# A change to a kernel

A Trainium2 kernel in raw Bass. Each change is traced through the code before it is run; then its result is given, and at the end why.

## The inputs

From the reference program:

~~~python
D_MODEL = 1024
BATCH = 1
SEQ = 512
DEPTH = 1
N_MIXERS = 2
POOL_EXPAND = 2
D_POOL = POOL_EXPAND * D_MODEL
POOL_WINDOWS = (2, 4, 8, 16)
N_POOL_GROUPS = len(POOL_WINDOWS)
POOL_GROUP = D_POOL // N_POOL_GROUPS
HEAD_DIM = 64
N_HEADS = D_MODEL // HEAD_DIM
N_KV = 4
HPG = N_HEADS // N_KV
D_ATT = N_HEADS * HEAD_DIM
D_KV = N_KV * HEAD_DIM
N_BRANCH = 3
CMP_BLOCK = 32
CMP_STRIDE = 16
CMP_HIDDEN = 4 * HEAD_DIM
SEL_BLOCK = 64
SEL_TOPN = 8
WINDOW = 256
Q_BLOCK = 64
NSA_SPLITS = (D_ATT, D_KV, D_KV, D_KV, D_KV, D_KV, D_KV, D_ATT, N_BRANCH * N_HEADS)
NSA_VALUE_SLOTS = (2, 4, 6)
D_NSA_IN = sum(NSA_SPLITS)
N_POOL_LAYERS = (DEPTH + N_MIXERS - 1) // N_MIXERS
N_NSA_LAYERS = DEPTH // N_MIXERS
DN_ALPHA = (2.0 * DEPTH) ** 0.25
DN_BETA = (8.0 * DEPTH) ** -0.25
LN_EPS = 1e-5
NEG_INF = -1e30
FORCE_SCORE = 1e9
CHUNK = 64
MIX_WIDTH = D_MODEL
CONV_W = MIX_WIDTH // 2
LRU_W = MIX_WIDTH - CONV_W
N_CONV_HEADS = 8
N_LRU_HEADS = 8
CONV_HD = CONV_W // N_CONV_HEADS
def setup_inputs(seed=0):
    out = dict(first_inputs(seed))
    for name, value in second_inputs(seed + 1).items():
        if name != "x":
            out[name + "_2"] = value
    return out
def setup_inputs(seed=0):
    import zlib
    import numpy as np
    out = dict(_drawn_inputs(seed))
    spreads = {}
    factors = {'pool_scale': 8.0,
     'norm1_g_2': 5.534,
     'conv_b_b_2': 3.409,
     'b_r_2': 21.672,
     'b_i_2': 8.0,
     'gn_a_2': 52.439,
     'gn_b_2': 59.463,
     'norm2_g_2': 25.721,
     'final_g_2': 25.55}
    for name, (base, spread) in spreads.items():
        noise = np.random.default_rng([zlib.crc32(name.encode()), seed]).standard_normal(out[name].shape)
        drawn = base * np.exp(spread * noise) if base else spread * noise
        out[name] = __import__('jax').numpy.asarray(drawn.astype(out[name].dtype))
    for name, factor in factors.items():
        out[name] = (out[name] * factor).astype(out[name].dtype)
    return out
~~~

## The kernel

This version passes the check below. Parts that the changes do not touch are left out, as marked.

~~~python
import concourse.bass as bass
from concourse import mybir
from contextlib import ExitStack
P = 128
T = 512
NT = T // P
DM = 1024
KD = DM // P
WINDOWS = (2, 4, 8, 16)
NG = len(WINDOWS)
GC = 4
PAD = 16
NKP = NG * GC
# ... lines 14 to 20 stand in the diff
TOPK = 16
NKEYS = 128
DKH = 64
RING = 8
STEPS = NT * HEADS
# ... lines 26 to 31 left out
C_CONVA, C_CONVB = 24, 36
# ... lines 33 to 39 stand in the diff
            return ctx.enter_context(nc.sbuf_tensor(name, shape, dt))
        def sem(name):
            return ctx.enter_context(nc.semaphore(name))
        xres = sb("xres", [P, NT, DM])
        ada = sb("ada", [P, 6, DM])
        lnw = sb("lnw", [P, 2, DM])
# ... lines 46 to 48 left out
        pars = sb("pars", [P, NPAR])
        cact = sb("cact", [P, KD])
        invcnt = sb("invcnt", [P, PAD])
        stats = sb("stats", [P, 16])
# ... lines 53 to 103 stand in the diff
        topv = sb("topv", [P, 2, TOPK])
        topi = sb("topi", [P, 2, TOPK], u32)
        topf = sb("topf", [P, 2, TOPK])
# ... lines 107 to 109 left out
        abf = sb("abf", [P, TOPK, 2])
        iota16 = sb("iota16", [P, TOPK])
        top1 = sb("top1", [P, 1])
# ... lines 113 to 129 stand in the diff
        grp_mm = sem("grp_mm")
        yin_ready = sem("yin_ready")
        acc_ready = sem("acc_ready")
        acc_mm = sem("acc_mm")
# ... lines 134 to 144 stand in the diff
            sem, ("xr_copied", "gg_ready", "gc_copied", "sig_ready", "sq_ready"))
        cx_ready, yb_ready, ya_ready, yT_ready = map(sem, ("cx_ready", "yb_ready", "ya_ready", "yT_ready"))
# ... lines 147 to 151 left out
        y2_mm, y2_read, h2_ready, h2_tr, h2T_ready = map(
            sem, ("y2_mm", "y2_read", "h2_ready", "h2_tr", "h2T_ready"))
        q_mm, q_copied, score_mm, score_ready = map(sem, ("q_mm", "q_copied", "score_mm", "score_ready"))
# ... lines 155 to 158 left out
        cur_ready, best_ready, exp_ready, idx_ready = map(sem, ("cur_ready", "best_ready", "exp_ready", "idx_ready"))
        dots_done, gelu_done, diag_ready = map(sem, ("dots_done", "gelu_done", "diag_ready"))
# ... lines 161 to 163 left out
        def row_on_all(row):
# ... lines 165 to 174 stand in the diff
                sp.dma_start(adaring[:, b % ADA_RING, :, :].rearrange("p k f -> p (k f)"),
                             w_ada[b, :, :]).then_inc(ada_arr[b % ADA_RING], 16)
            def load_grp(g):
# ... lines 178 to 241 stand in the diff
                sp.wait_ge(out_ready, t + 1)
                sp.dma_start(out[bass.ds(t * P, P), :], outb).then_inc(out_stored, 16)
                sp.wait_ge(out_stored, 16 * t + 16)
                sp.sem_inc(outb_free, 1)
        @block.gpsimd
        def _(pool):
# ... lines 248 to 251 left out
            nc.gpsimd.iota(invcnt[:, :], pattern=[[1, PAD]], base=1, channel_multiplier=0,
                           allow_small_or_imprecise_dtypes=True).then_inc(consts, 1)
# ... lines 254 to 262 stand in the diff
                    pool.sem_inc(pool_go, 1)
                    for n in range(TOPK):
                        pool.wait_ge(slot_free, 2 * TOPK * i + TOPK * e + n + 1)
                        pool.sem_inc(pool_go, 1)
                        nc.gpsimd.indirect_dma_start(
                            ring[:, n % RING, :], None, experts,
                            bass.IndirectOffsetOnAxis(ap=idx[:, e, n:n + 1], axis=0)).then_inc(arr[n % RING], 16)
# ... lines 270 to 278 stand in the diff
                def ada_sum(i):
                    pe.wait_ge(acc_ready, ADA_PER_G * g + i + 1)
                    if i < GC:
                        pe.wait_ge(z_ready, GC * g + i + 1)
                    else:
                        pe.wait_ge(ada_added, ADA_PER_G * g + i - 1)
                    bank = GC + i if i < GC else GC + i - 2
# ... lines 286 to 301 stand in the diff
                        ada_sum(4)
                        ada_sum(5)
                pe.wait_ge(m_ready, GC * g + GC)
                pe.wait_ge(grp_arr, 16 * g + 16)
                for d in range(GC):
                    for c in range(GC):
                        last = mm(ps[d][:, :], lhsT=wgrp[:, c, d * P:(d + 1) * P], rhs=pooled[:, c, :],
                                  start=(c == 0), stop=(c == GC - 1))
# ... lines 310 to 323 stand in the diff
                    bank = ps[t] if k < 4 else ps[4 + t]
                    last = nc.tensor.transpose(bank[:, (k % 4) * P:(k % 4 + 1) * P],
                                               h1tmp[:, t % 2, k * P:(k + 1) * P], ident[:, :])
                last.then_inc(h1_tr, 1)
            def head_means(n):
                pe.wait_ge(sq_ready, n + 1)
                if n:
# ... lines 331 to 353 stand in the diff
                        mm(ps[5][:, :], lhsT=bdr[:, j, :], rhs=cx[:, 0:T], start=True, stop=True).then_inc(gates_mm, 1)
                        mm(ps[6][:, :], lhsT=bdi[:, j, :], rhs=cx[:, 0:T], start=True, stop=True).then_inc(gates_mm, 1)
            head_means(2 * NJ - 2)
            head_means(2 * NJ - 1)
            pe.wait_ge(yT_ready, 2 * NJ)
            pe.wait_ge(wout2_in, 16)
# ... lines 360 to 413 left out
            with pe.Fori(0, NT, 1) as t:
# ... lines 415 to 417 left out
                with pe.Fori(0, HEADS // 2, 1) as i:
                    for e in range(2):
                        for n in range(TOPK):
                            pe.wait_ge(diag_ready, t * (HEADS * TOPK) + i * (2 * TOPK) + TOPK * e + n + 1)
                            for half in range(2):
                                last = mm(ps[half][:, :], lhsT=diag[:, n % RING, :],
                                          rhs=ring[:, n % RING, DM + half * T:DM + (half + 1) * T],
                                          start=False, stop=False)
                            last.then_inc(slot_free, 1)
                for half in range(2):
                    last = mm(ps[half][:, :].rearrange("p (a b) -> p a b", a=4), lhsT=zeros, rhs=zero_rows, start=False, stop=True)
# ... lines 429 to 434 stand in the diff
            nc.scalar.activation(lscr[:, 0, :], lscr[:, 0, :], ACT.Exp, scale=-1.0).then_inc(lam_exp, 1)
            act.wait_ge(lam_one, 2)
            nc.scalar.activation(lscr[:, 0, :], lscr[:, 0, :], ACT.Ln).then_inc(lam_ln, 1)
# ... lines 438 to 452 stand in the diff
            for t in range(NT + 1):
                if t < NT:
                    root(13, 2 * t + 1)
                    root(14, 2 * t + 2)
# ... lines 457 to 464 stand in the diff
                act.wait_ge(norm_mm, n + 1)
# ... lines 466 to 484 stand in the diff
                                         bias=pars[:, bias + j:bias + j + 1]).then_inc(sig_ready, 1)
# ... lines 486 to 493 stand in the diff
                nc.scalar.activation(sqb[:, 0:T], gg[:, 0:T], ACT.Square).then_inc(sq_ready, 1)
# ... lines 495 to 502 left out
            def copy_h2T(t):
                act.wait_ge(h2_tr, t + 1)
                for b in range(2):
                    dst = lnw if b == 0 else ada
                    nc.scalar.copy(dst[:, 0:2, :].rearrange("p a (k f) -> p (a k) f", k=2)[:, :, t * P:(t + 1) * P],
# ... lines 508 to 515 stand in the diff
            act.wait_ge(h2_ready, NT)
            for h in range(HEADS + 1):
                if h < HEADS:
                    act.wait_ge(q_mm, h + 1)
# ... lines 520 to 527 stand in the diff
                copy_h2T(t)
            for h in range(HEADS + 1):
                if h < HEADS:
                    act.wait_ge(q_mm, HEADS + h + 1)
                    nc.scalar.copy(qT[:, h % 2, P:T], ps[2 + h % 2][:, 0:T - P]).then_inc(q_copied, 1)
# ... lines 533 to 536 left out
            with act.Fori(0, NT, 1) as t:
                with act.Fori(0, HEADS // 2, 1) as i:
# ... lines 539 to 545 stand in the diff
                                                 dots[:, e, BATCH * b:BATCH * (b + 1)], ACT.Gelu).then_inc(gelu_done, 1)
                            if b == 3:
                                act.wait_ge(best_ready, step + 2)
                                nc.scalar.activation(best[:, :], best[:, :], ACT.Exp,
                                                     accum_out=esum[:, :]).then_inc(exp_ready, 1)
                root(14, 3 * NT + 1 + t)
# ... lines 552 to 557 stand in the diff
            nc.vector.memset(headmean[:, :], 0.0)
# ... lines 559 to 576 left out
            tt(lrate[:, :], lscr[:, 0, :], lscr[:, 1, :], ALU.add)
# ... lines 578 to 584 stand in the diff
                    dve.wait_ge(acc_mm, b - 1)
                dst = adaacc[:, b % 2, :]
                for k in range(KD):
                    w = adaring[:, b % ADA_RING, k, :]
                    if k == 0:
                        last = ts(dst, w, cact[:, 0:1], None, ALU.mult)
                    else:
                        dve.drain()
                        last = stt(dst, w, cact[:, k:k + 1], dst, ALU.mult, ALU.add)
                last.then_inc(acc_ready, 1)
                dve.wait_ge(acc_ready, b + 1)
                dve.sem_inc(ada_used, 1)
            def ada_add(b):
                dve.wait_ge(acc_mm, b + 1)
                q, c = b // 4, (b % 4) * ADA_W
# ... lines 600 to 605 stand in the diff
                    dve.drain()
                    last = stt(dst, dst, 1.0, ntmp[:, c:c + ADA_W], ALU.add, ALU.mult)
                last.then_inc(ada_added, 1)
            def window(g, s):
                w = WINDOWS[g]
                dve.wait_ge(u_ready, GC * g + s + 1)
                src, shift = upad[:, s, :], 1
# ... lines 613 to 649 left out
            def rms_scale(src, junk, col, nth):
# ... lines 651 to 654 left out
                ts(stats[:, col:col + 1], stats[:, col:col + 1], 1.0 / DM, EPS, ALU.mult, ALU.add).then_inc(var_ready, 1)
# ... lines 656 to 665 stand in the diff
                    stt(row[:, c], row[:, c], ALPHA, ps[4 * half + t][:, :], ALU.mult, ALU.add)
                    dve.drain()
                    nc.vector.bn_stats(stats[:, 6 * half:6 * half + 6], row[:, c])
# ... lines 669 to 680 left out
                if t >= 2:
                    dve.wait_ge(h1_tr, t - 1)
                rms_scale(row, h1, 14, 2 * t + 2)
# ... lines 684 to 689 stand in the diff
            dve.sem_inc(pads2, 1)
            def par(col, j):
                return pars[:, col + j:col + j + 1]
# ... lines 693 to 699 left out
            for j in range(NJ):
# ... lines 701 to 721 left out
                dve.drain()
# ... lines 723 to 729 stand in the diff
                w = C_CONVA + 3 * j
                ca = ya[:, 0:T]
                ts(ca, vp[:, 0:T], pars[:, w:w + 1], None, ALU.mult)
# ... lines 733 to 738 left out
                nc.vector.tensor_tensor_scan(h, a, u, 0.0, ALU.mult, ALU.add)
# ... lines 740 to 746 stand in the diff
            for t in range(NT):
                dve.wait_ge(y2_mm, 2 * t + 2)
                row, hrow = xres[:, t, :], h2[:, t, :]
                dve.drain()
                for half in range(2):
                    c = slice(half * T, (half + 1) * T)
                    last = tt(xtmp[:, c], ps[2 * t + half][:, :], ada[:, 2, c], ALU.mult)
# ... lines 754 to 761 left out
            def choose(part, to):
# ... lines 763 to 794 left out
                if part == 4:
# ... lines 796 to 802 left out
                    nc.vector.tensor_copy(idx[:, to, :], idxf).then_inc(idx_ready, 1)
                if part == 5:
                    nc.vector.reciprocal(esum[:, :], esum[:, :])
# ... lines 806 to 817 stand in the diff
            dve.sem_inc(vconsts, 1)
            dve.sem_inc(outb_free, 1)
            dve.wait_ge(fing_in, 16)
            slots = {0: [0], 1: [1], 2: [2], 3: [3, 4], 5: [5]}
            with dve.Fori(0, NT, 1) as t:
                nc.vector.tensor_copy(h2cur, h2[:, t, :])
                dve.drain()
                with dve.Fori(0, HEADS // 2, 1) as i:
                    for e in range(2):
                        step = t * HEADS + i * 2 + e
                        for b in range(TOPK // BATCH):
                            for n in range(BATCH * b, BATCH * (b + 1)):
                                dve.wait_ge(arr[n % RING], step * (16 * TOPK // RING) + 16 * (n // RING + 1))
                                urow = ring[:, n % RING, 0:DM]
                                nc.vector.tensor_tensor_reduce(
# ... lines 833 to 839 stand in the diff
                                dve.sem_inc(vec_go, 1)
                            for part in slots.get(b, ()):
                                choose(part, 1 - e)
                            dve.wait_ge(gelu_done, step * (TOPK // BATCH) + b + 1)
# ... lines 844 to 857 left out
def kernel(**inputs):
# ... lines 859 to 867 left out
    w_in = a["pool_w_in"][0].reshape(KD, P, 2, NG, GC, P)
    w_in = w_in.transpose(3, 2, 4, 1, 0, 5).reshape(NG, 2 * GC, P, DM)
    w_in2 = a["w_in_2"][0].reshape(KD, P, 5, NJ, P)
    w_in2 = w_in2[:, :, [3, 4, 1, 2, 0]].transpose(3, 2, 1, 0, 4).reshape(NJ, 5, P, DM)
    w_ada = a["w_ada_2"][0].reshape(KD, P, NADA, ADA_W).transpose(2, 1, 0, 3).reshape(NADA, P, KD * ADA_W)
    arrays = {
        "x": a["x"][0],
        "xT": a["x"][0].T,
        "par": np.concatenate([
            channels(a["c_2"]), channels(a["pool_scale"]), channels(a["conv_a_w_2"][0]),
            channels(a["conv_b_w_2"][0]), channels(a["conv_b_b_2"]), channels(a["b_r_2"].reshape(1, -1)),
            channels(a["b_i_2"].reshape(1, -1)), channels(a["lru_lambda_2"].reshape(1, -1)), channels(a["gn_a_2"]),
            channels(a["gn_b_2"])], axis=1),
# ... lines 881 to 887 stand in the diff
        "w_r": a["w_r_2"][0].reshape(NJ, 2, 64, 64).transpose(1, 2, 0, 3),
        "w_i": a["w_i_2"][0].reshape(NJ, 2, 64, 64).transpose(1, 2, 0, 3),
# ... lines 890 to 905 left out
~~~

## The check

Each version is built for the chip and then run in the instruction-level simulator with its race detector on. The run must end, and the outputs must be finite and agree with the reference within bounds. A version can fail by a data race, a semaphore race, a deadlock, NaN or inf, wrong values, a read of memory that it has not written, or a refusal by the build. The simulator fills memory that was never written with NaN and refuses most reads of bytes that still belong to an earlier tile.

## Change 1, to the kernel above

~~~diff
--- before.py
+++ after.py
@@ -14,7 +14,11 @@
 ADA_W = 256
 ADA_PER_G = 6
 NADA = NG * ADA_PER_G
-ADA_RING = 4
+ADA_RING = 2
+RAW = 3
+NIN = NG * 8
+NWO = 16
+NRES = 4
 NJ = 4
 XR, GR, GCT, XA, GB = range(5)
 HEADS = 8
@@ -33,7 +37,7 @@
 C_CBB, C_BR, C_BI, C_LAM, C_GNA, C_GNB, NPAR = 52, 56, 60, 64, 68, 72, 76
 def mixers_and_peer(nc, x, xT, par, ln_g, ln_b, w_in, w_grp, w_out, w_ada, b_ada, norm1, w_in2,
                     w_r, w_i, w_out2, norm2, w_q, keysT, experts, final_g, out):
-    f32, u32 = mybir.dt.float32, mybir.dt.uint32
+    f32, u32, f32r = mybir.dt.float32, mybir.dt.uint32, mybir.dt.float32r
     ALU, ACT, AX = mybir.AluOpType, mybir.ActivationFunctionType, mybir.AxisListType
     with ExitStack() as ctx:
         def sb(name, shape, dt=f32):
@@ -53,51 +57,61 @@
         lrate = sb("lrate", [P, NJ])
         lscr = sb("lscr", [P, 2, NJ])
         KB = 256
-        arena = sb("arena", [P, 156 * KB + 128])
+        ARENA = (nc.sbuf_base + 31) // 32 * 32
+        arena = sb("arena", [P, 156 * KB])
         def view(kb, n):
             at = int(kb * KB)
             return arena[:, at:at + n]
-        xT_s = view(0, KD * T).rearrange("p (k t) -> p k t", k=KD)
-        upad = view(16, GC * (PAD + T)).rearrange("p (c t) -> p c t", c=GC)
-        wa = view(24.25, PAD + T)
-        wb = view(26.3125, PAD + T)
-        pooled = view(28.375, GC * T).rearrange("p (c t) -> p c t", c=GC)
-        zs = view(36.375, GC * T).rearrange("p (c t) -> p c t", c=GC)
-        wgrp = view(44.375, GC * T).rearrange("p (c d) -> p c d", c=GC)
-        inring = view(52.375, 8 * DM).rearrange("p (s k f) -> p s k f", s=8, k=KD)
-        adaring = view(84.375, ADA_RING * KD * ADA_W).rearrange("p (r k f) -> p r k f", r=ADA_RING, k=KD)
-        yin = view(116.375, NKP * T).rearrange("p (c t) -> p c t", c=NKP)
-        adaacc = view(148.375, 2 * ADA_W).rearrange("p (a f) -> p a f", a=2)
-        ntmp = view(150.375, DM)
-        wout0 = view(84.375, NKP * T).rearrange("p (k f) -> p k f", k=NKP)
-        wout1 = view(52.375, NKP * T).rearrange("p (k f) -> p k f", k=NKP)
-        h1tmp = view(36.375, 2 * DM).rearrange("p (a f) -> p a f", a=2)
-        h1T = view(0, KD * T).rearrange("p (k t) -> p k t", k=KD)
-        in2 = view(16, 5 * DM).rearrange("p (s k f) -> p s k f", s=5, k=KD)
-        yT = view(36.375, 2 * NJ * T).rearrange("p (k t) -> p k t", k=2 * NJ)
-        wout2 = view(52.375, KD * DM).rearrange("p (k f) -> p k f", k=KD)
-        wq = view(84.375, KD * DM).rearrange("p (k f) -> p k f", k=KD)
-        tmp = [view(116.375 + 2.015625 * i, T + 4) for i in range(15)]
+        def parts(name, kb, slots, n):
+            t = nc.alloc_sbuf_tensor_at(name, [P, slots, 2, n], f32r, offset=ARENA + int(kb * 1024))
+            return t
+        xT_hl = parts("xT_hl", 0, KD, T)
+        raw = view(32, RAW * DM).rearrange("p (r f) -> p r f", r=RAW)
+        w_hl = parts("w_hl", 44, 2, DM)
+        adaring = view(60, ADA_RING * KD * ADA_W).rearrange("p (r k f) -> p r k f", r=ADA_RING, k=KD)
+        upad = view(76, GC * (PAD + T)).rearrange("p (c t) -> p c t", c=GC)
+        wa = view(84.25, PAD + T)
+        wb = view(86.3125, PAD + T)
+        pooled = view(88.375, GC * T).rearrange("p (c t) -> p c t", c=GC)
+        zs = view(96.375, GC * T).rearrange("p (c t) -> p c t", c=GC)
+        wgrp = view(104.375, GC * T).rearrange("p (c d) -> p c d", c=GC)
+        adaacc = view(112.375, 2 * ADA_W).rearrange("p (a f) -> p a f", a=2)
+        ntmp = view(114.375, DM)
+        xT_s = view(124, KD * T).rearrange("p (k t) -> p k t", k=KD)
+        yin = view(124, NKP * T).rearrange("p (c t) -> p c t", c=NKP)
+        yin_hi = nc.alloc_sbuf_tensor_at("yin_hi", [P, NKP, T], f32r, offset=ARENA)
+        yin_lo = nc.alloc_sbuf_tensor_at("yin_lo", [P, NKP, T], f32r, offset=ARENA + 124 * 1024)
+        wres_hl = parts("wres_hl", 60, NRES, DM)
+        h1tmp = view(96.375, 2 * DM).rearrange("p (a f) -> p a f", a=2)
+        h1T_hl = parts("h1T_hl", 0, KD, T)
+        wout2 = view(60, KD * DM).rearrange("p (k f) -> p k f", k=KD)
+        yT = view(92, 2 * NJ * T).rearrange("p (k t) -> p k t", k=2 * NJ)
+        tmp = [view(108 + 2.015625 * i, T + 4) for i in range(15)]
         xrp, cx, rt, iu, den, aa, om, hh, gg, gcs, vp, ya, sqa, sqb, rn = tmp
-        bdr = view(148.375, NJ * P).rearrange("p (j f) -> p j f", j=NJ)
-        bdi = view(150.375, NJ * P).rearrange("p (j f) -> p j f", j=NJ)
-        keys = view(152.375, HEADS * NKEYS).rearrange("p (h n) -> p h n", h=HEADS)
-        xtmp = view(116.375, DM)
-        h2 = view(0, NT * DM).rearrange("p (t f) -> p t f", t=NT)
-        ring = view(16, RING * 2 * DM).rearrange("p (r f) -> p r f", r=RING)
-        scores = view(116.375, (STEPS + 1) * 2 * NKEYS).rearrange("p (s n) -> p s n", s=STEPS + 1)
-        diag = view(84.375, RING * P).rearrange("p (r f) -> p r f", r=RING)
-        outb = view(88.375, DM)
-        zeros = view(92.375, P)
-        cur = view(80.0, 2 * NKEYS).rearrange("p (c n) -> p c n", c=2)
-        cand = view(81.0, TOPK * TOPK).rearrange("p (a b) -> p a b", a=TOPK)
-        hot = view(82.0, TOPK * 2 * TOPK).rearrange("p (k c a) -> p k c a", k=TOPK, c=2)
-        rest = view(149.5, 2 * NKEYS)
-        gate, dots, acts = (view(151.5 + 0.125 * i, 2 * TOPK).rearrange("p (e n) -> p e n", e=2) for i in range(3))
-        idxf = view(151.875, TOPK)
+        bdr = view(140, NJ * P).rearrange("p (j f) -> p j f", j=NJ)
+        bdi = view(142, NJ * P).rearrange("p (j f) -> p j f", j=NJ)
+        xtmp = view(124, DM)
+        wq = view(0, KD * DM).rearrange("p (k f) -> p k f", k=KD)
+        h2 = view(108, NT * DM).rearrange("p (t f) -> p t f", t=NT)
+        ring = view(32, RING * 2 * DM).rearrange("p (r f) -> p r f", r=RING)
+        scores = view(124, STEPS * 2 * NKEYS).rearrange("p (s n) -> p s n", s=STEPS)
+        cur = view(96, 2 * NKEYS).rearrange("p (c n) -> p c n", c=2)
+        cand = view(97, TOPK * TOPK).rearrange("p (a b) -> p a b", a=TOPK)
+        hot = view(98, TOPK * 2 * TOPK).rearrange("p (k c a) -> p k c a", k=TOPK, c=2)
+        rest = view(100, 2 * NKEYS)
+        keys = view(102, HEADS * NKEYS).rearrange("p (h n) -> p h n", h=HEADS)
+        diag = view(0, RING * P).rearrange("p (r f) -> p r f", r=RING)
+        outb = view(4, DM)
+        zeros = view(8, P)
+        gate, dots, acts = (view(106 + 0.125 * i, 2 * TOPK).rearrange("p (e n) -> p e n", e=2) for i in range(3))
+        idxf = view(106.5, TOPK)
         h2cur = ada[:, 2, :]
         qT = ada[:, 4, :].rearrange("p (a t) -> p a t", a=2)
         fing = ada[:, 3, :]
+        def hl_of(n):
+            if NIN + NWO - NRES <= n < NIN + NWO:
+                return wres_hl[:, n - (NIN + NWO - NRES), :, :]
+            return w_hl[:, n % 2, :, :]
         def h2T_of(k):
             return lnw[:, k // 2, (k % 2) * T:(k % 2 + 1) * T] if k < 4 else \
                 ada[:, (k - 4) // 2, (k % 2) * T:(k % 2 + 1) * T]
@@ -113,17 +127,20 @@
         esum = sb("esum", [P, 1])
         idx = sb("idx", [P, 2, TOPK], u32)
         ps = [ctx.enter_context(nc.psum_tensor(f"ps{i}", [P, T], f32)) for i in range(8)]
-        par_in, xT_in, bada_in, x_in, ln_in = map(sem, ("par_in", "xT_in", "bada_in", "x_in", "ln_in"))
-        in_arr = [sem(f"in_arr{s}") for s in range(8)]
+        par_in, bada_in, x_in, ln_in = map(sem, ("par_in", "bada_in", "x_in", "ln_in"))
+        xT_in = [sem(f"xT_in{i}") for i in range(KD // 2)]
+        raw_arr = [sem(f"raw_arr{r}") for r in range(RAW)]
+        hi_ready, lo_ready = sem("hi_ready"), sem("lo_ready")
+        w_mm = sem("w_mm")
+        x_hi, x_lo = sem("x_hi"), sem("x_lo")
+        yin_hi_ready, yin_lo_ready = sem("yin_hi_ready"), sem("yin_lo_ready")
+        h1_hi, h1_lo = sem("h1_hi"), sem("h1_lo")
         grp_arr, ntmp_in = sem("grp_arr"), sem("ntmp_in")
         ada_arr = [sem(f"ada_arr{r}") for r in range(ADA_RING)]
-        wout_arr = [sem(f"wout_arr{i}") for i in range(4)]
-        in2_arr = [sem(f"in2_arr{s}") for s in range(5)]
         bd_in, keys_in, wout2_in, wq_in, fing_in = map(sem, ("bd_in", "keys_in", "wout2_in", "wq_in", "fing_in"))
         consts = sem("consts")
         vconsts = sem("vconsts")
         cact_ready = sem("cact_ready")
-        in_mm = sem("in_mm")
         u_ready = sem("u_ready")
         z_ready = sem("z_ready")
         m_ready = sem("m_ready")
@@ -134,11 +151,10 @@
         ada_used = sem("ada_used")
         ada_added = sem("ada_added")
         yout_mm = sem("yout_mm")
-        h1_ready, h1_tr, h1T_ready = sem("h1_ready"), sem("h1_tr"), sem("h1T_ready")
+        h1_ready, h1_tr = sem("h1_ready"), sem("h1_tr")
         lam_exp, lam_one, lam_ln, lrate_ready = map(sem, ("lam_exp", "lam_one", "lam_ln", "lrate_ready"))
         bd_zero = sem("bd_zero")
         pads2 = sem("pads2")
-        in2_mm = sem("in2_mm")
         gates_mm = sem("gates_mm")
         norm_mm = sem("norm_mm")
         xr_copied, gg_ready, gc_copied, sig_ready, sq_ready = map(
@@ -165,10 +181,16 @@
             return row.rearrange("(a n) -> a n", a=1).to_broadcast([P, DM])
         @block.sync
         def _(sp):
-            def load_in(g, s):
-                if g:
-                    sp.wait_ge(in_mm, 8 * (g - 1) + s + 1)
-                sp.dma_start(inring[:, s, :, :].rearrange("p k f -> p (k f)"), w_in[g, s, :, :]).then_inc(in_arr[s], 16)
+            def load_chunk(n):
+                if n >= RAW:
+                    sp.wait_ge(lo_ready, n - RAW + 1)
+                if n < NIN:
+                    src = w_in[n // 8, n % 8, :, :]
+                elif n < NIN + NWO:
+                    src = w_out[n - NIN, :, :]
+                else:
+                    src = w_in2[(n - NIN - NWO) // 5, (n - NIN - NWO) % 5, :, :]
+                sp.dma_start(raw[:, n % RAW, :], src).then_inc(raw_arr[n % RAW], 16)
             def load_ada(b):
                 if b >= ADA_RING:
                     sp.wait_ge(ada_used, b - ADA_RING + 1)
@@ -178,64 +200,53 @@
                 if g:
                     sp.wait_ge(grp_mm, GC * g)
                 sp.dma_start(wgrp.rearrange("p c d -> p (c d)"), w_grp[g, :, :]).then_inc(grp_arr, 16)
-            sp.dma_start(pars[:, :], par).then_inc(par_in, 16)
-            load_in(0, 0)
             for k in range(0, KD, 2):
-                sp.dma_start(xT_s[:, k:k + 2, :], xT[k * P:(k + 2) * P, :].rearrange("(k p) t -> p k t", p=P)).then_inc(xT_in, 16)
-            load_in(0, 1)
+                sp.dma_start(xT_s[:, k:k + 2, :], xT[k * P:(k + 2) * P, :].rearrange("(k p) t -> p k t", p=P)).then_inc(xT_in[k // 2], 16)
+                if k == 0:
+                    load_chunk(0)
+                    sp.dma_start(pars[:, :], par).then_inc(par_in, 16)
+            load_chunk(1)
             load_ada(0)
-            load_in(0, 2)
-            load_in(0, 3)
-            for b in range(1, ADA_RING):
-                load_ada(b)
-            for s in range(4, 8):
-                load_in(0, s)
-            load_grp(0)
+            load_chunk(2)
+            load_ada(1)
             for n in range(6):
-                sp.dma_start(ada[:, n, :], row_on_all(b_ada[n * DM:(n + 1) * DM])).then_inc(bada_in, 16)
-            sp.dma_start(ntmp, row_on_all(norm1)).then_inc(ntmp_in, 16)
+                load_chunk(3 + n)
+                load_ada(2 + n)
+                if n == 2:
+                    load_grp(0)
             for g in range(1, NG):
                 for s in range(8):
-                    load_in(g, s)
-                    if s < ADA_PER_G:
-                        load_ada(ADA_PER_G * (g - 1) + s + ADA_RING)
-                load_grp(g)
+                    if 8 * g + s >= 9:
+                        load_chunk(8 * g + s)
+                    if 0 < s <= ADA_PER_G and ADA_PER_G * g + s - 1 >= 8:
+                        load_ada(ADA_PER_G * g + s - 1)
+                    if s == 5:
+                        load_grp(g)
                 if g == 1:
+                    sp.dma_start(lnw[:, 0, :], row_on_all(ln_g)).then_inc(ln_in, 16)
+                    sp.dma_start(lnw[:, 1, :], row_on_all(ln_b)).then_inc(ln_in, 16)
+                    sp.wait_ge(ada_added, 8)
+                    sp.dma_start(ntmp, row_on_all(norm2)).then_inc(ntmp_in, 16)
+                if g == 2:
                     for t in range(NT):
                         sp.dma_start(xres[:, t, :], x[t * P:(t + 1) * P, :]).then_inc(x_in, 16)
-                    sp.dma_start(lnw[:, 0, :], row_on_all(ln_g)).then_inc(ln_in, 16)
-                    sp.dma_start(lnw[:, 1, :], row_on_all(ln_b)).then_inc(ln_in, 16)
-                if g == 2:
-                    sp.wait_ge(ada_added, 8)
-                    sp.dma_start(ntmp, row_on_all(norm2)).then_inc(ntmp_in, 16)
-            for b in range(ADA_PER_G * (NG - 1) + ADA_RING, NADA):
-                load_ada(b)
-            sp.wait_ge(ada_used, NADA)
-            for i in range(2):
-                sp.dma_start(wout0[:, 8 * i:8 * i + 8, :].rearrange("p k f -> p (k f)"),
-                             w_out[0, :, 8 * i * T:(8 * i + 8) * T]).then_inc(wout_arr[i], 16)
-            sp.wait_ge(in_mm, 8 * NG)
-            for i in range(2):
-                sp.dma_start(wout1[:, 8 * i:8 * i + 8, :].rearrange("p k f -> p (k f)"),
-                             w_out[1, :, 8 * i * T:(8 * i + 8) * T]).then_inc(wout_arr[2 + i], 16)
-            sp.wait_ge(grp_mm, GC * NG)
-            for s in range(5):
-                sp.dma_start(in2[:, s, :, :].rearrange("p k f -> p (k f)"), w_in2[0, s, :, :]).then_inc(in2_arr[s], 16)
-            sp.wait_ge(ada_added, NADA)
-            sp.dma_start(keys.rearrange("p h n -> p (h n)"), keysT).then_inc(keys_in, 16)
+            for n in range(NIN, NIN + NWO + 2):
+                load_chunk(n)
+            sp.wait_ge(yout_mm, 2 * NT)
             sp.wait_ge(bd_zero, 2)
             for e in range(2):
                 r = slice(64 * e, 64 * e + 64)
                 sp.dma_start(bdr[r, :, r], w_r[e, :, :, :]).then_inc(bd_in, 16)
                 sp.dma_start(bdi[r, :, r], w_i[e, :, :, :]).then_inc(bd_in, 16)
-            sp.wait_ge(yout_mm, NT)
+            for n in range(NIN + NWO + 2, NIN + NWO + 5 * NJ):
+                load_chunk(n)
+                if n == NIN + NWO + 6:
+                    sp.wait_ge(h1_tr, NT)
+                    sp.dma_start(wout2.rearrange("p k f -> p (k f)"), w_out2).then_inc(wout2_in, 16)
+            sp.wait_ge(w_mm, NIN + NWO + 5 * NJ)
             sp.dma_start(wq.rearrange("p k f -> p (k f)"), w_q).then_inc(wq_in, 16)
-            sp.wait_ge(yout_mm, 2 * NT)
-            sp.dma_start(wout2.rearrange("p k f -> p (k f)"), w_out2).then_inc(wout2_in, 16)
-            for j in range(1, NJ):
-                for s in range(5):
-                    sp.wait_ge(in2_mm, 5 * (j - 1) + s + 1)
-                    sp.dma_start(in2[:, s, :, :].rearrange("p k f -> p (k f)"), w_in2[j, s, :, :]).then_inc(in2_arr[s], 16)
+            sp.wait_ge(y2_mm, 2 * NT)
+            sp.dma_start(keys.rearrange("p h n -> p (h n)"), keysT).then_inc(keys_in, 16)
             sp.wait_ge(h2_ready, NT)
             sp.dma_start(fing, row_on_all(final_g)).then_inc(fing_in, 16)
             with sp.Fori(0, NT, 1) as t:
@@ -254,9 +265,17 @@
             pool.wait_ge(consts, 4)
             nc.gpsimd.affine_select(out=ident[:, :], in_=ident[:, :], compare_op=ALU.not_equal, fill=1.0,
                                     base=0, pattern=[[-1, P]], channel_multiplier=1).then_inc(consts, 1)
-            pool.wait_ge(ada_added, NADA)
+            def lo_part(n):
+                pool.wait_ge(hi_ready, n + 1)
+                nc.gpsimd.tensor_tensor(hl_of(n)[:, 1, :], raw[:, n % RAW, :], hl_of(n)[:, 0, :].bitcast(f32),
+                                        ALU.subtract).then_inc(lo_ready, 1)
+            for n in range(NIN + NWO + 2):
+                lo_part(n)
+            pool.wait_ge(yout_mm, 2 * NT)
             nc.gpsimd.memset(bdr, 0.0).then_inc(bd_zero, 1)
             nc.gpsimd.memset(bdi, 0.0).then_inc(bd_zero, 1)
+            for n in range(NIN + NWO + 2, NIN + NWO + 5 * NJ):
+                lo_part(n)
             with pool.Fori(0, STEPS // 2, 1) as i:
                 for e in range(2):
                     pool.wait_ge(idx_ready, 2 * i + e + 1)
@@ -270,9 +289,18 @@
         @block.tensor
         def _(pe):
             mm = nc.tensor.matmul
+            def split_mm(dst, lhs, rhs, first, final):
+                mm(dst, lhsT=lhs[0], rhs=rhs[0], start=first, stop=False)
+                mm(dst, lhsT=lhs[0], rhs=rhs[1], start=False, stop=False)
+                return mm(dst, lhsT=lhs[1], rhs=rhs[0], start=False, stop=final)
+            def chunk_mm(dst, w, x_hl):
+                for k in range(KD):
+                    c = slice(k * P, (k + 1) * P)
+                    last = split_mm(dst, (w[:, 0, c], w[:, 1, c]), (x_hl[:, k, 0, :], x_hl[:, k, 1, :]), k == 0, k == KD - 1)
+                last.then_inc(w_mm, 1)
             pe.sem_inc(yin_ready, GC)
             pe.sem_inc(z_ready, GC)
-            pe.wait_ge(xT_in, 16 * KD // 2)
+            pe.wait_ge(x_lo, KD)
             pe.wait_ge(consts, 5)
             pe.wait_ge(vconsts, 1)
             with pe.Fori(0, NG, 1) as g:
@@ -286,16 +314,13 @@
                     mm(ps[bank][:, 0:ADA_W], lhsT=ones[:, :], rhs=adaacc[:, i % 2, :],
                        start=True, stop=True).then_inc(acc_mm, 1)
                 for s in range(2 * GC):
-                    pe.wait_ge(in_arr[s], 16 * g + 16)
+                    pe.wait_ge(lo_ready, 8 * g + s + 1)
                     if s < GC:
                         pe.wait_ge(yin_ready, GC * g + s + 1)
                     else:
                         k = s - GC
                         pe.wait_ge(ada_added, ADA_PER_G * g + (k + 1 if k < 2 else k + 3))
-                    for k in range(KD):
-                        last = mm(ps[s][:, :], lhsT=inring[:, s, k, :], rhs=xT_s[:, k, :],
-                                  start=(k == 0), stop=(k == KD - 1))
-                    last.then_inc(in_mm, 1)
+                    chunk_mm(ps[s][:, :], w_hl[:, s % 2, :, :], xT_hl)
                     if s < 4:
                         ada_sum(s)
                     if s == 4:
@@ -310,14 +335,28 @@
                     last.then_inc(grp_mm, 1)
             pe.wait_ge(yin_ready, GC + NKP)
             pe.wait_ge(ada_added, NADA)
-            for half, w in ((0, wout0), (1, wout1)):
+            def wout_mm(c, t, first, final):
+                bank = ps[4 * (c // 8) + t]
+                w = hl_of(NIN + c)
+                for i in range(2):
+                    k, f = 2 * (c % 8) + i, slice(i * T, (i + 1) * T)
+                    tok = slice(t * P, (t + 1) * P)
+                    last = split_mm(bank[:, :], (yin_hi[:, k, tok], yin_lo[:, k, tok]), (w[:, 0, f], w[:, 1, f]),
+                                    first and i == 0, final and i == 1)
+                return last
+            for c in range(NWO - NRES):
+                pe.wait_ge(lo_ready, NIN + c + 1)
+                pe.wait_ge(yin_lo_ready, min(2 * (c % 8) + 2, NKP))
                 for t in range(NT):
-                    for k in range(NKP):
-                        if t == 0 and k % 8 == 0:
-                            pe.wait_ge(wout_arr[2 * half + k // 8], 16)
-                        last = mm(ps[4 * half + t][:, :], lhsT=yin[:, k, t * P:(t + 1) * P], rhs=w[:, k, :],
-                                  start=(k == 0), stop=(k == NKP - 1))
-                    last.then_inc(yout_mm, 1)
+                    last = wout_mm(c, t, c % 8 == 0, c == 7)
+                last.then_inc(w_mm, 1)
+            pe.wait_ge(lo_ready, NIN + NWO)
+            pe.wait_ge(yin_lo_ready, NKP)
+            for t in range(NT):
+                for c in range(NWO - NRES, NWO):
+                    last = wout_mm(c, t, False, c == NWO - 1)
+                last.then_inc(yout_mm, 2)
+            pe.sem_inc(w_mm, NRES)
             for t in range(NT):
                 pe.wait_ge(h1_ready, t + 1)
                 for k in range(KD):
@@ -331,23 +370,21 @@
                     pe.wait_ge(rn_ready, n)
                 mm(ps[7][:, :], lhsT=headmean[:, :], rhs=(sqb if n % 2 == 0 else sqa)[:, 0:T],
                    start=True, stop=True).then_inc(norm_mm, 1)
-            pe.wait_ge(h1T_ready, 2 * NT)
-            pe.wait_ge(bd_in, 64)
+            pe.wait_ge(h1_lo, 2 * NT)
             read_by = {XR: xr_copied, GR: gg_ready, GCT: gc_copied, XA: v_ready, GB: ya_ready}
             for j in range(NJ):
                 for s in range(5):
-                    pe.wait_ge(in2_arr[s], 16 * (j + 1))
+                    n = NIN + NWO + 5 * j + s
+                    pe.wait_ge(lo_ready, n + 1)
                     if j:
                         pe.wait_ge(read_by[s], j)
-                    for k in range(KD):
-                        last = mm(ps[s][:, :], lhsT=in2[:, s, k, :], rhs=h1T[:, k, :],
-                                  start=(k == 0), stop=(k == KD - 1))
-                    last.then_inc(in2_mm, 1)
+                    chunk_mm(ps[s][:, :], hl_of(n), h1T_hl)
                     if j and s == XR:
                         head_means(2 * j - 2)
                     if j and s == GR:
                         head_means(2 * j - 1)
                     if s == GCT:
+                        pe.wait_ge(bd_in, 64)
                         pe.wait_ge(cx_ready, j + 1)
                         if j:
                             pe.wait_ge(sig_ready, 2 * j)
@@ -429,6 +466,21 @@
                 last.then_inc(tile_mm, 1)
         @block.scalar
         def _(act):
+            def hi_part(n):
+                act.wait_ge(raw_arr[n % RAW], 16 * (n // RAW + 1))
+                if NIN + NWO - NRES <= n < NIN + NWO:
+                    act.wait_ge(ada_used, NADA)
+                elif n >= 2:
+                    act.wait_ge(w_mm, n - 1 - (NRES if n in (NIN + NWO, NIN + NWO + 1) else 0))
+                nc.scalar.copy(hl_of(n)[:, 0, :], raw[:, n % RAW, :]).then_inc(hi_ready, 1)
+            hi_part(0)
+            for k in range(KD):
+                act.wait_ge(xT_in[k // 2], 16)
+                nc.scalar.copy(xT_hl[:, k, 0, :], xT_s[:, k, :]).then_inc(x_hi, 1)
+            hi_part(1)
+            for n in range(6):
+                act.dma_start(ada[:, n, :], row_on_all(b_ada[n * DM:(n + 1) * DM])).then_inc(bada_in, 16)
+            act.dma_start(ntmp, row_on_all(norm1)).then_inc(ntmp_in, 16)
             act.wait_ge(par_in, 16)
             nc.scalar.activation(cact[:, :], pars[:, C_C:C_C + KD], ACT.Silu).then_inc(cact_ready, 1)
             act.wait_ge(lam_one, 1)
@@ -438,15 +490,22 @@
             act.wait_ge(vconsts, 1)
             for g in range(NG):
                 for s in range(GC):
-                    act.wait_ge(in_mm, 8 * g + s + 1)
+                    act.wait_ge(w_mm, 8 * g + s + 1)
                     if g:
                         act.wait_ge(m_ready, GC * (g - 1) + s + 1)
                     nc.scalar.copy(upad[:, s, PAD:], ps[s][:, :]).then_inc(u_ready, 1)
+                    hi_part(8 * g + s + 2)
                 for s in range(GC):
-                    act.wait_ge(in_mm, 8 * g + GC + s + 1)
+                    act.wait_ge(w_mm, 8 * g + GC + s + 1)
                     if g:
                         act.wait_ge(yin_ready, GC * g + s + 1)
                     nc.scalar.activation(zs[:, s, :], ps[GC + s][:, :], ACT.Silu).then_inc(z_ready, 1)
+                    hi_part(8 * g + GC + s + 2)
+            for c in range(NKP):
+                act.wait_ge(yin_ready, GC + c + 1)
+                nc.scalar.copy(yin_hi[:, c, :], yin[:, c, :]).then_inc(yin_hi_ready, 1)
+            for n in range(NIN + 2, NIN + NWO + 2):
+                hi_part(n)
             def root(col, nth):
                 act.wait_ge(var_ready, nth)
                 nc.scalar.activation(stats[:, col:col + 1], stats[:, col:col + 1], ACT.Sqrt).then_inc(root_ready, 1)
@@ -457,8 +516,8 @@
                 if t:
                     act.wait_ge(h1_tr, t)
                     for b in range(2):
-                        nc.scalar.copy(h1T[:, 4 * b:4 * b + 4, (t - 1) * P:t * P],
-                                       ps[4 * b + t - 1][:, :].rearrange("p (k f) -> p k f", k=4)).then_inc(h1T_ready, 1)
+                        nc.scalar.copy(h1T_hl[:, 4 * b:4 * b + 4, 0, (t - 1) * P:t * P],
+                                       ps[4 * b + t - 1][:, :].rearrange("p (k f) -> p k f", k=4)).then_inc(h1_hi, 1)
             act.wait_ge(lrate_ready, 1)
             act.wait_ge(pads2, 1)
             def head_root(n):
@@ -466,19 +525,25 @@
                 if n:
                     act.wait_ge(yT_ready, n)
                 nc.scalar.activation(rn[:, 0:T], ps[7][:, :], ACT.Sqrt, bias=stats[:, 15:16]).then_inc(rn_ready, 1)
+            def next_hi(i):
+                if i + 2 < 5 * NJ:
+                    hi_part(NIN + NWO + i + 2)
             for j in range(NJ):
-                act.wait_ge(in2_mm, 5 * j + XR + 1)
+                act.wait_ge(w_mm, NIN + NWO + 5 * j + XR + 1)
                 nc.scalar.copy(xrp[:, 3:3 + T], ps[XR][:, :]).then_inc(xr_copied, 1)
+                next_hi(5 * j + XR)
                 if j:
                     head_root(2 * j - 2)
-                act.wait_ge(in2_mm, 5 * j + GR + 1)
+                act.wait_ge(w_mm, NIN + NWO + 5 * j + GR + 1)
+                next_hi(5 * j + GR)
                 if j:
                     act.wait_ge(yT_ready, 2 * j - 1)
                 nc.scalar.activation(gg[:, 0:T], ps[GR][:, :], ACT.Gelu).then_inc(gg_ready, 1)
                 if j:
                     head_root(2 * j - 1)
-                act.wait_ge(in2_mm, 5 * j + GCT + 1)
+                act.wait_ge(w_mm, NIN + NWO + 5 * j + GCT + 1)
                 nc.scalar.copy(gcs[:, 0:T], ps[GCT][:, :]).then_inc(gc_copied, 1)
+                next_hi(5 * j + GCT)
                 for n, (dst, bias) in enumerate(((rt, C_BR), (iu, C_BI))):
                     act.wait_ge(gates_mm, 2 * j + n + 1)
                     nc.scalar.activation(dst[:, 0:T], ps[5 + n][:, :], ACT.Sigmoid,
@@ -486,8 +551,10 @@
                 act.drain()
                 nc.scalar.activation(rt[:, 0:T], rt[:, 0:T], ACT.Tanh,
                                      scale=lrate[:, j:j + 1]).then_inc(tanh_ready, 1)
+                next_hi(5 * j + XA)
                 act.wait_ge(om_ready, j + 1)
                 nc.scalar.activation(om[:, 0:T], om[:, 0:T], ACT.Sqrt).then_inc(om_root, 1)
+                next_hi(5 * j + GB)
                 act.wait_ge(yb_ready, j + 1)
                 if j:
                     act.wait_ge(norm_mm, 2 * j - 1)
@@ -508,8 +575,12 @@
                                    ps[2 * t + b][:, :].rearrange("p (k f) -> p k f", k=4)).then_inc(h2T_ready, 1)
             def copy_score(h, t0, t1, bank, nth):
                 act.wait_ge(score_mm, nth)
+                s0 = t0 * HEADS + h - 1
                 for c in range(2):
-                    nc.scalar.copy(scores[:, t0 * HEADS + h:(t1 - 1) * HEADS + h + 1:HEADS, c * NKEYS:(c + 1) * NKEYS],
+                    if s0 < 0:
+                        nc.scalar.copy(cur[:, c, :], ps[bank + c][:, 0:NKEYS]).then_inc(score_ready, 1)
+                        continue
+                    nc.scalar.copy(scores[:, s0:s0 + (t1 - 1 - t0) * HEADS + 1:HEADS, c * NKEYS:(c + 1) * NKEYS],
                                    ps[bank + c][:, 0:(t1 - t0) * NKEYS].rearrange("p (t n) -> p t n", t=t1 - t0)
                                    ).then_inc(score_ready, 1)
             copy_h2T(0)
@@ -520,8 +591,6 @@
                     nc.scalar.copy(qT[:, h % 2, 0:P], ps[h % 2][:, 0:P]).then_inc(q_copied, 1)
                 if h:
                     copy_score(h - 1, 0, 1, 2 + 2 * ((h - 1) % 2), h)
-            act.drain()
-            nc.scalar.copy(cur.rearrange("p c n -> p (c n)"), scores[:, 0, :]).then_inc(cur_ready, 1)
             act.wait_ge(best_ready, 1)
             nc.scalar.activation(best[:, :], best[:, :], ACT.Exp, accum_out=esum[:, :]).then_inc(exp_ready, 1)
             for t in range(1, NT):
@@ -539,7 +608,7 @@
                     for e in range(2):
                         step = t * HEADS + i * 2 + e
                         act.wait_ge(idx_ready, step + 1)
-                        nc.scalar.copy(cur.rearrange("p c n -> p (c n)"), scores[:, step + 1, :]).then_inc(cur_ready, 1)
+                        nc.scalar.copy(cur.rearrange("p c n -> p (c n)"), scores[:, step, :]).then_inc(cur_ready, 1)
                         for b in range(TOPK // BATCH):
                             act.wait_ge(dots_done, step * TOPK + BATCH * (b + 1))
                             nc.scalar.activation(acts[:, e, BATCH * b:BATCH * (b + 1)],
@@ -552,6 +621,9 @@
         @block.vector
         def _(dve):
             tt, ts, stt = nc.vector.tensor_tensor, nc.vector.tensor_scalar, nc.vector.scalar_tensor_tensor
+            for k in range(KD):
+                dve.wait_ge(x_hi, k + 1)
+                tt(xT_hl[:, k, 1, :], xT_s[:, k, :], xT_hl[:, k, 0, :].bitcast(f32), ALU.subtract).then_inc(x_lo, 1)
             for b in (upad[:, :, 0:PAD], wa[:, 0:PAD], wb[:, 0:PAD]):
                 nc.vector.memset(b, 0.0)
             nc.vector.memset(stats[:, 15:16], EPS)
@@ -578,7 +650,6 @@
             dve.drain()
             ts(lrate[:, :], lrate[:, :], -4.0, None, ALU.mult).then_inc(lrate_ready, 1)
             dve.wait_ge(cact_ready, 1)
-            dve.wait_ge(bada_in, 96)
             def ada_block(b):
                 dve.wait_ge(ada_arr[b % ADA_RING], 16 * (b // ADA_RING + 1))
                 if b >= 2:
@@ -600,6 +671,7 @@
                 i = b % ADA_PER_G
                 bank = ps[GC + i if i < GC else GC + i - 2]
                 dst = ada[:, q, c:c + ADA_W]
+                dve.wait_ge(bada_in, 96)
                 last = tt(dst, bank[:, 0:ADA_W], dst, ALU.add)
                 if q in (1, 4):
                     dve.wait_ge(ntmp_in, 16 if q == 1 else 32)
@@ -656,10 +728,19 @@
                 dve.wait_ge(root_ready, nth)
                 nc.vector.reciprocal(stats[:, col:col + 1], stats[:, col:col + 1])
                 dve.drain()
+            for c in range(NKP):
+                dve.wait_ge(yin_hi_ready, c + 1)
+                tt(yin_lo[:, c, :], yin[:, c, :], yin_hi[:, c, :].bitcast(f32), ALU.subtract).then_inc(yin_lo_ready, 1)
+            def h1_lo_part(t):
+                dve.wait_ge(h1_hi, 2 * t + 2)
+                for b in range(2):
+                    dst = h1T_hl[:, 4 * b:4 * b + 4, :, t * P:(t + 1) * P]
+                    tt(dst[:, :, 1, :], ps[4 * b + t][:, :].rearrange("p (k f) -> p k f", k=4),
+                       dst[:, :, 0, :].bitcast(f32), ALU.subtract).then_inc(h1_lo, 1)
             dve.wait_ge(x_in, 16 * NT)
             dve.wait_ge(ln_in, 32)
             for t in range(NT):
-                dve.wait_ge(yout_mm, NT + t + 1)
+                dve.wait_ge(yout_mm, 2 * (t + 1))
                 row, h1 = xres[:, t, :], h1tmp[:, t % 2, :]
                 for half in range(2):
                     c = slice(half * T, (half + 1) * T)
@@ -684,6 +765,8 @@
                 stt(h1, row, stats[:, 14:15], ada[:, 1, :], ALU.mult, ALU.mult)
                 dve.drain()
                 tt(h1, h1, ada[:, 0, :], ALU.add).then_inc(h1_ready, 1)
+            for t in range(NT):
+                h1_lo_part(t)
             nc.vector.memset(xrp[:, 0:3], 0.0)
             nc.vector.memset(vp[:, 0:2], 0.0)
             dve.drain()
@@ -723,7 +806,7 @@
                 stt(o, a, 1.0, o, ALU.add, ALU.mult)
                 dve.drain()
                 ts(o, o, 0.0, None, ALU.max).then_inc(om_ready, 1)
-                dve.wait_ge(in2_mm, 5 * j + XA + 1)
+                dve.wait_ge(w_mm, NIN + NWO + 5 * j + XA + 1)
                 dve.wait_ge(gc_copied, j + 1)
                 tt(vp[:, 2:2 + T], gcs[:, 0:T], ps[XA][:, :], ALU.mult).then_inc(v_ready, 1)
                 dve.drain()
@@ -740,7 +823,7 @@
                 dve.drain()
                 dve.wait_ge(gg_ready, j + 1)
                 tt(y, y, h, ALU.mult).then_inc(yb_ready, 1)
-                dve.wait_ge(in2_mm, 5 * j + GB + 1)
+                dve.wait_ge(w_mm, NIN + NWO + 5 * j + GB + 1)
                 tt(ca, ca, ps[GB][:, :], ALU.mult).then_inc(ya_ready, 1)
             head_norm(2 * NJ - 2)
             head_norm(2 * NJ - 1)
@@ -806,12 +889,12 @@
                     dve.drain()
                     ts(gate[:, to, :], best[:, :], esum[:, 0:1], None, ALU.mult)
                     dve.drain()
-            dve.wait_ge(cur_ready, 1)
+            dve.wait_ge(score_ready, 2)
             for part in range(5):
                 choose(part, 0)
             dve.wait_ge(exp_ready, 1)
             choose(5, 0)
-            nc.vector.memset(scores[:, STEPS, :], 0.0)
+            nc.vector.memset(scores[:, STEPS - 1, :], 0.0)
             dve.wait_ge(score_ready, STEPS)
             nc.vector.memset(zeros, 0.0)
             dve.drain()
@@ -833,7 +916,7 @@
                                     out=urow, in0=urow, in1=h2cur, scale=1.0, scalar=0.0, op0=ALU.mult,
                                     op1=ALU.add, accum_out=dots[:, e, n:n + 1]).then_inc(dots_done, 1)
                             if b == 0:
-                                dve.wait_ge(cur_ready, step + 2)
+                                dve.wait_ge(cur_ready, step + 1)
                                 dve.sem_inc(vec_go, 1)
                             if b == 5:
                                 dve.wait_ge(exp_ready, step + 2)
@@ -881,7 +964,7 @@
         "ln_g": a["ln_g"][0], "ln_b": a["ln_b"][0],
         "w_in": w_in,
         "w_grp": a["pool_w_grp"][0].reshape(NG, GC, P, T).transpose(0, 2, 1, 3).reshape(NG, P, GC * T),
-        "w_out": a["pool_w_out"][0].reshape(NKP, P, 2, T).transpose(2, 1, 0, 3).reshape(2, P, NKP * T),
+        "w_out": a["pool_w_out"][0].reshape(8, 2, P, 2, T).transpose(3, 0, 2, 1, 4).reshape(NWO, P, DM),
         "w_ada": w_ada,
         "b_ada": a["b_ada_2"][0], "norm1": a["norm1_g_2"][0],
         "w_in2": w_in2,
~~~

### Trace

1. Hunks in order.
- Constants: ADA_RING 4→2; RAW=3, NIN=32, NWO=16, NRES=4; f32r added.
- Arena re-laid; f32r tensors placed at byte offsets inside it; `hl_of` picks a w_hl or wres_hl slot.
- Semaphores: in_mm, in2_mm, in_arr, in2_arr, wout_arr, h1T_ready go; raw_arr, hi_ready, lo_ready, w_mm, x_hi/x_lo, yin_hi/lo_ready, h1_hi/lo come.
- SP: one weight stream `load_chunk(n)`, n=0..67, with new places for the ada, grp, norm2, keys, wq and wout2 loads.
- Pool: `lo_part`. PE: `split_mm`, three products each; w_out in 16 chunks, four of them resident.
- ACT: `hi_part`, b_ada/norm1 DMAs, h1T and yin hi copies, scores shifted by one with step 0 in cur.
- DVE: lo parts, moved bada wait, w_mm waits. Host: w_out relaid.

2. Layout in KiB. xT_hl is 8·2·512·4 = 32, at 0–32; raw 32–44; w_hl 2·8, 44–60; adaring 60–76; upad 8.25, to 84.25; wa and wb end at 88.375; pooled to 96.375; zs to 104.375; wgrp to 112.375; adaacc to 114.375; ntmp to 118.375; yin 124–156. Late: ring 32–96, cur 96, cand 97, hot 98–100, rest 100–101, keys 102–106, gate/dots/acts/idxf above 106, h2 108–124, scores 32·256·4 = 32, 124–156. No simultaneous pair overlaps, and the arena shrinks by 512 bytes per partition. ARENA rounds up `nc.sbuf_base`; whether the builder places `arena` at that same 32-byte boundary is not in the printed lines.

3. raw and w_hl. Chunk n goes to raw[n%3] after lo_ready ≥ n−2, so chunk n−3 has been read by Pool, and by ACT before that. raw_arr[n%3] reaches 16(n//3+1) with one DMA in flight per semaphore. hi_part(n) waits w_mm ≥ n−1, so chunk n−2, the last user of slot n%2, is multiplied. Pool writes the lo half after hi_ready n+1. n=2: w_mm 1; n=33: w_mm 32. Inside the loop PE uses s%2, equal to (8g+s)%2. These close.

4. Does the SP order deadlock with two ada slots? Order: chunk 0, 1, ada 0, chunk 2, ada 1, chunk 3 (lo 1), ada 2 (ada_used 1), chunk 4, ada 3, chunk 5 (lo 3), ada 4, grp 0, chunk 6, ada 5, chunk 7, ada 6, chunk 8 (lo 6), ada 7 (ada_used 6). lo 3 needs hi_part(2), after w_mm 1 only. PE's ada_sum(2) needs ada 2, which sits behind chunk 3 and lo 1. In g=1: chunks 9, 10, 11, then ada 8 (ada_used 7), chunk 12 with ada 9, chunk 13 with ada 10, grp 1 (grp_mm 4), chunk 14 with ada 11, chunk 15. g=2 loads 12–17, g=3 loads 18–23: all 24. No request stands behind its own consumer; DVE's exact interleaving is in left-out lines.

5. norm1 on ACT's queue and norm2 on SP's share ntmp_in. norm2 waits `ada_added, 8`, after blocks 4–7 have waited 16 and read norm1, so the increments cannot mix. All bada DMAs are covered by the full 96 wait, moved just before the first read of ada.

6. xT_s (124–140) against yin. ACT copies after xT_in[k//2]; DVE subtracts after x_hi; PE waits x_lo 8. DVE's first yin write follows PE products, so both readers are done.

7. Is yin_hi, at 0–32, written while PE reads xT_hl? `yin_ready, GC+c+1` alone would not prevent it, but ACT first passes w_mm 32 in its loop, so all w_in products have completed. yin_lo shares bytes with yin: element-wise in place, after ACT's read by yin_hi_ready.

8. wres_hl (60–92) overlays adaring, upad, wa, wb and part of pooled. hi_part(44..47) waits ada_used 24, and ACT already waited yin_ready 20, after the last windows and group products. Closed for each tenant.

9. w_out arithmetic. Chunk c holds k=2(c%8)+i for half c//8; the host transpose (half, pair, P, two, T) agrees. Banks ps[4·half+t]; start at c=0 and 8, i=0; stop at c=7 and 15. yout_mm rises by 2 per t to 8, and DVE waits 2(t+1), when both halves of t are finished. Each bank holds one open group.

10. w_mm accounting. Chunks 0–43 give 44, `pe.sem_inc(w_mm, NRES)` makes 48, then 20 more make 68. hi_part(48) waits 43 (slot 0's last user is chunk 42), hi_part(49) waits 44, hi_part(50) waits 49. Values fit.

11. Can the sequencer increment arrive early? The Trainium skill's PSUM page says an increment on a sequencer-only instruction is no completion signal for earlier matmuls. Before it, PE waits lo_ready 48, which proves w_mm 42 through hi_part(43) but not chunks 42 and 43. On paper 42+4 could meet hi_part(48)'s 43. Between chunk 43 and the increment stand 4·4·2·3 = 96 matmuls. The skill gives TensorE a 64-deep queue with MATMULs completing in order, so dispatching all 96 means at least some 32 have left the queue and chunks 42 and 43 are complete. Physical exposure closes; whether the detector credits queue order rather than a wait stays open.

12. h1T. ACT writes hi into 0–32 after h1_tr; the transposes follow every yout matmul in PE order, and MATMULs complete in program order, so yin_hi is free. DVE's lo waits h1_hi 2t+2 and then reads the bank ACT has left: no two engines share a bank. PE waits h1_lo 8.

13. in2 stream. next_hi(i) needs w_mm 49+i. For XA it comes after tanh; PE's XA follows the gates, which ACT's sigmoid waits already covered. GB's hi is made by next_hi(GCT), so PE never waits on something behind itself. The last, i=17, makes chunk 67. wout2 waits h1_tr 4 (wres finished). wq over h1T_hl waits w_mm 68, keys over yT waits y2_mm 8, and bdr over yin_lo waits yout_mm 8.

14. Scores. Step 0: s0=−1 goes to cur, two increments, and DVE waits score_ready 2. Step m sits at m−1; h=7, t=1..3 gives 14, 22, 30; index 31 is zeroed for the final read. The loop's ACT write of scores[step] supplies step+1, and cur_ready is one lower throughout. diag, outb and zeros over wq follow score_ready 32.

15. Operands. Pool touches SBUF only; DVE's h1 lo has one PSUM input; matmul pairs are both f32r with 512 columns or fewer. hi·hi + hi·lo + lo·hi drops only lo·lo, so values should stay close.

16. No certain fault appears. The riskiest new access is hi_part(48) overwriting w_hl slot 0, closed by `n - 1 - NRES` with in-order matmuls; the unguarded `pe.sem_inc(w_mm, NRES)` is the leading doubt, as a semaphore race, ahead of placement by `alloc_sbuf_tensor_at`. The forecast is a pass.

Verdict before the run: it passes the check (chance of passing: 63 in 100).

### Result

The version failed with a semaphore race.

~~~text
SemaphoreRace: PE (I-1402) increments semaphore 113:w_mm from 44 to 48 and is not ordered after Activation (I-2811)'s wait for it >= 43, which can be met by PE (I-1277) (incremented it to 43) and also by this update: on hardware the wait may pass after either.
~~~

## Trying a fix

Step 11's open doubt: PE's `pe.sem_inc(w_mm, NRES)`, 44 to 48, is unordered against Activation's wait for 43 in `hi_part(48)`. A PE wait for `NIN + NWO - NRES`, 44, before it orders it after every counted increment, and leaves later counts alone.

~~~diff
--- before.py
+++ after.py
@@ -357,4 +357,5 @@
                     last = wout_mm(c, t, False, c == NWO - 1)
                 last.then_inc(yout_mm, 2)
+            pe.wait_ge(w_mm, NIN + NWO - NRES)
             pe.sem_inc(w_mm, NRES)
             for t in range(NT):
~~~

Chunks 0 to 43 supply exactly 44 increments, all issued before the new wait, so it cannot deadlock. The jump to 48 then follows the increments that the waits for 43 and 44 count, and chunk 48 still gives 49. No space or total changes. The remaining risk is a second fault later in the relaid arena, in the f32r operands or in left-out lines, which the first race may have hidden. Chance of passing: 80 in 100.

The patched version passed the check.

The run confirms that the added wait removes the reported race and that no second fault stops this check; the patched version was not run on a chip. It cures the fault: the jump now follows the completions of chunks 42 and 43. It gives up no overlap that the code shows, because PE's next work waits for `h1_ready`, which already needs resident products issued after chunk 43. No other printed place needs the same mend.

## Why change 1 failed

For a wait for at least a count, an uncounted increment is safe if it is ordered after the wait, or after the increments that the wait counted. The bare jump had neither order: PE's last wait on ACT's progress before it reaches only to `hi_part(47)`, and a sequencer increment does not follow matmul completion. Chunk 43's own increment has the second order, as it completes behind chunk 42's.

Before the change, `in_mm` and `in2_mm` were separate counters and rose only with matmuls.

On a chip harm is unlikely, by step 11's count and queue depth.

The trace in hindsight. Step 11 found the right line and argued from the queue depth that chunks 42 and 43 were physically complete, while it left the detector's view open. The deciding question has two halves: does the jump follow ACT's wait, or does a wait or a completion order put it after the increments counted there? Printed code answered no to both, and the check lists a semaphore race among its failures.

Step 10's "Values fit" checked totals, not who may supply each value. Step 16 ranked the semaphore race as the leading doubt, yet called the slot closed by `n - 1 - NRES`, the very wait that is ambiguous, and forecast a pass.

Step 11's count of 96 matmuls is right. The patched version needs no such count: PE waits for 44 itself.

To carry over. When a bare `sem_inc` is added to a counter that other instructions also raise, list each wait whose threshold lies at or below the new value and look for a line that makes the increment follow that wait, or follow the increments that the wait counts. An argument from queue depth that the data is already complete does not supply that order; a wait on the counter itself, just before the bare increment, does.
